# A change to a kernel

A Trainium2 kernel in Tile for eight cores. Each change is traced through the code before it is run; then its result is given, and at the end why.

## The inputs

From the reference program:

~~~python
D_MODEL = 1024
BATCH = 1
SEQ = 512
DEPTH = 2
N_META = 16
BLOCK = 128
WINDOW = 128
ATT_HEADS = 8
ATT_KV_HEADS = 2
HEAD_DIM = 64
SSM_HEADS = 16
SSM_HEAD_DIM = 64
SSM_INNER = SSM_HEADS * SSM_HEAD_DIM
SSM_GROUPS = 2
SSM_STATE = 64
SSM_CONV = 4
CONF_DIM = D_MODEL
CONF_KERNEL = 31
D_FF = 4 * D_MODEL
EPS = 1e-6
LN_EPS = 1e-5
Q_W = ATT_HEADS * HEAD_DIM
KV_W = ATT_KV_HEADS * HEAD_DIM
BC_W = SSM_GROUPS * SSM_STATE
XBC_W = SSM_INNER + 2 * BC_W
S_Q = Q_W
S_K = S_Q + KV_W
S_V = S_K + KV_W
S_Z = S_V + SSM_INNER
S_XBC = S_Z + XBC_W
IN_W = S_XBC + SSM_HEADS
MIX_W = Q_W + SSM_INNER
N_EVEN = (DEPTH + 1) // 2
N_ODD = DEPTH // 2
FRONT_PAD = BLOCK - N_META
kernel_name = "hybrid_swa_ssd_conformer_trunk"
~~~

The reference program's inputs, by name, type and shape, before any split over the cores:

~~~text
x: bfloat16 [1, 512, 1024]
meta_tokens: bfloat16 [16, 1024]
mix_norm_even: bfloat16 [1, 1024]
w_in: bfloat16 [1, 1024, 3088]
ssm_conv_w: bfloat16 [1, 4, 1280]
ssm_conv_b: bfloat16 [1, 1280]
dt_bias: bfloat16 [1, 16]
a_log: bfloat16 [1, 16]
d_skip: bfloat16 [1, 16]
ssm_norm_w: bfloat16 [1, 1024]
q_norm: bfloat16 [1, 64]
k_norm: bfloat16 [1, 64]
sinks: bfloat16 [1, 8]
w_out: bfloat16 [1, 1536, 1024]
mix_norm_odd: bfloat16 [1, 1024]
pw1_w: bfloat16 [1, 1024, 2048]
pw1_b: bfloat16 [1, 2048]
dw_w: bfloat16 [1, 31, 1024]
dw_b: bfloat16 [1, 1024]
ln_g: bfloat16 [1, 1024]
ln_b: bfloat16 [1, 1024]
pw2_w: bfloat16 [1, 1024, 1024]
pw2_b: bfloat16 [1, 1024]
mlp_norm: bfloat16 [2, 1024]
w_up: bfloat16 [2, 1024, 4096]
w_down: bfloat16 [2, 4096, 1024]
~~~

## The kernel

This version passes the check below. Parts that the changes do not touch are left out, as marked.

~~~python
import numpy as np
import ml_dtypes
import concourse.bass as bass
from concourse import mybir
BF = mybir.dt.bfloat16
F32 = mybir.dt.float32
AF = mybir.ActivationFunctionType
OP = mybir.AluOpType
AX = mybir.AxisListType
EPS = 1e-6
LN_EPS = 1e-5
NEG = -1e30
ALL = ("core_a", "core_b", "hbm")
G8 = [list(range(8))]
def input_shard_spec():
    return {
        "dt_bias": (None, ALL),
        "a_log": (None, ALL),
        "d_skip": (None, ALL),
        "sinks": (None, ALL),
        "ssm_norm_w": (None, ALL),
        "w_out": (None, None, ALL),
# ... lines 23 to 33 left out
C_ID, C_TRI, C_SEL, C_DIST = 0, 128, 256, 512
D_M1, D_CUR, D_PREV, D_M2, D_M0 = 0, 17, 145, 273, 290
D_TC, D_TP, D_TM = 435, 563, 691
D_END = 963
C_END = C_DIST + D_END
BIG = 1e30
def _consts():
# ... lines 41 to 64 left out
    c[:, C_DIST:C_END] = d
    return c.astype(ml_dtypes.bfloat16)
R_CWX, R_CWB, R_CBX, R_CBB, R_SN, R_QK, R_GO, R_GM = 0, 4, 8, 9, 10, 11, 12, 13
R_BA, R_BG, R_DWB, R_LNG, R_LNB, R_P2B, R_DW = 15, 16, 17, 18, 19, 20, 21
DBG = False
class Half:
    pass
def kernel(tc, ins, outs):
    nc = tc.nc
    out = outs[0]
    V, S, T, P, D = nc.vector, nc.scalar, nc.tensor, nc.gpsimd, nc.sync
# ... lines 76 to 81 left out
    def grp(pid):
        return pid // 4
    from contextlib import ExitStack
    with ExitStack() as es:
        W = es.enter_context(tc.sbuf_pool(name="wts", bufs=1))
        K = es.enter_context(tc.sbuf_pool(name="keep", bufs=1))
        X = es.enter_context(tc.sbuf_pool(name="tmp", bufs=2))
        RX = es.enter_context(tc.sbuf_pool(name="rx", bufs=3))
        PM = es.enter_context(tc.psum_pool(name="pm", bufs=3))
        PY = es.enter_context(tc.psum_pool(name="py", bufs=1))
        PA = es.enter_context(tc.psum_pool(name="pa", bufs=2))
        PS = es.enter_context(tc.psum_pool(name="ps", bufs=2))
        def dbg(name, ap, shape, dt):
            if DBG:
                t = nc.dram_tensor("dbg_" + name, list(shape), dt)
                nc.sync.dma_start(out=t[tuple(slice(None) for _ in shape)], in_=ap)
        def after(later, earlier, sync=False):
            cls = mybir.DependencyClass.Sync if sync else mybir.DependencyClass.NoSync
            tc.add_manual_dep(later.ins, earlier.ins.name, mybir.DependencyInfo(cls, mybir.DependencyReason.DATA), reason="order")
        xt = K.tile([80, 1024], BF, name="xt", tag="EB")
# ... lines 102 to 105 left out
        ct = W.tile([128, C_END], BF, name="ct")
        S.dma_start(out=ct[:, 0:256], in_=ctab[:, 0:256])
        gT = K.tile([128, 8], BF, name="gT")
        S.dma_start(out=gT[:], in_=ins["mix_norm_even"][0].rearrange("(k p) -> p k", p=128))
        dw_in = K.tile([31, 128], BF, name="dw_in")
        S.dma_start(out=dw_in[:], in_=ins["dw_w"][0])
        ident = ct[:, C_ID:C_ID + 128]
        tri = ct[:, C_TRI:C_TRI + 128]
        cg = W.tile([128, 2, 128], BF, name="cg")
        ones, blk64 = cg[:, 0, :], cg[:, 1, :]
        V.memset(ones, 1.0)
        e01 = W.tile([128, 2, 2], BF, name="e01")
# ... lines 118 to 120 left out
        sel2 = W.tile([16, 2, 128], F32, name="sel2")
# ... lines 122 to 124 left out
        ec = K.tile([128, 4], F32, name="ec")
# ... lines 126 to 128 left out
        def power(o, i, scale, p, bias=None):
            S.activation(o, i, AF.Ln, scale=scale, bias=ec[0:i.shape[0], 0:1] if bias is None else bias)
            return S.activation(o, o, AF.Exp, scale=p)
        zw = K.tile([128, 512], BF, name="zw")
        V.memset(zw[:], 0.0)
        def warm(n, behind=None, cols=512):
            wps = PA.tile([128, 512], F32, name="at", tag="at")
            for i in range(n):
                m = T.matmul(wps[:, 0:cols], lhsT=zw[:, 0:128], rhs=zw[:, 0:cols], start=True, stop=True)
                if i == 0 and behind is not None:
                    after(m, behind)
        beats = []
        def beat(f):
            def g(*a, **k):
                m = f(*a, **k)
                beats.append(m)
                return m
            return g
        def fill(n, cols=256):
            for m in beats:
                warm(n, m, cols)
            beats.clear()
        warm(12)
        win = W.tile([128, 8, 578], BF, name="win", tag="win")
        wi = ins["w_in"][0].rearrange("(k p) c -> p k c", p=128)
        g_s = grp(pid_s)
        offs = [(0, 768 + pid_s * 128, 128), (128, 1792 + pid_s * 128, 128), (256, 2816 + g_s * 64, 64),
                (320, 2944 + g_s * 64, 64), (384, pid_s * 64, 64), (448, 512 + g_s * 64, 64),
                (512, 640 + g_s * 64, 64), (576, 3072 + pid_s * 2, 2)]
        def load_win(idx, gate=None):
            for o, src, w in [offs[i] for i in idx]:
                d = D.dma_start(out=win[:, :, o:o + w], in_=wi[:, :, bass.ds(src, w)])
                if gate is not None:
                    after(d, gate, sync=True)
            return d
        load_win((4, 5, 6, 7))
        junk = K.tile([80, 1024], BF, name="junk", tag="EA")
        ssx = K.tile([80, 4], F32, name="ssx")
        S.activation(junk[:, 0:560], xt[:, 0:560], AF.Square, accum_out=ssx[:, 0:1])
        V.scalar_tensor_tensor(junk[:, 560:], xt[:, 560:], 1.0, xt[:, 560:], OP.mult, OP.mult, accum_out=ssx[:, 1:2])
        V.tensor_scalar(ssx[:, 2:3], ssx[:, 1:2], 1.0 / 1024, EPS, OP.mult, OP.add)
        power(ssx[:, 3:4], ssx[:, 0:1], 1.0 / 1024, -0.5, bias=ssx[:, 2:3])
        dgx = K.tile([80, 2, 80], BF, name="dgx")
        V.tensor_scalar(dgx[:, 0, :], ident[0:80, 0:80], ssx[:, 3:4], None, OP.mult)
        V.scalar_tensor_tensor(dgx[:, 1, :], ident[0:80, 0:80], ssx[:, 3:4], dgx[:, 0, :], OP.mult, OP.subtract)
        up = [PM.tile([128, 4, 80], F32, name="up", tag="mm") for _ in range(2)]
        for k in range(8):
            for lo in range(2):
                m_up = T.matmul(up[k // 4][:, k % 4, :], lhsT=xt[:, k * 128:(k + 1) * 128], rhs=dgx[:, lo, :], start=lo == 0, stop=lo == 1)
        fl = [K.tile([128, 8, 32], BF, name=f"fl{i}") for i in range(2)]
        uT = [K.tile([128, 8, 272], BF, name="uTA", tag="partA"), K.tile([128, 8, 256], BF, name="uTB", tag="partB")]
        warm(8, m_up)
        def gain_k(j, n):
            return gT[:, 4 * j:4 * j + 4].unsqueeze(2).to_broadcast([128, 4, n])
        for i in range(2):
            for j in range(2):
                v_up = V.tensor_tensor(fl[i][:, 4 * j:4 * j + 4, :], up[j][:, :, 32 * i:32 * i + 32], gain_k(j, 32), OP.mult)
        for j in range(2):
            V.tensor_tensor(uT[0][:, 4 * j:4 * j + 4, 0:16], up[j][:, :, 64:80], gain_k(j, 16), OP.mult)
        turn = []
        def in_turn(trigger):
            if turn:
                after(trigger, turn[-1])
            turn.append(trigger)
        def ag(stream, dst, src, pattern="R p f -> S p R f", kind="repeat", rows=None):
            dsts = [dst] + ([rows[0]] if rows else [])
            with tc.collective(replica_groups=G8, shared_outs=dsts, sems=len(dsts), stream=stream) as cc:
                inc = cc.remote_dma_broadcast_einops(dst, src, remote_sem=cc.sems[0], **{kind: pattern})
                in_turn(cc.last_trigger)
                cc.wait_inc(cc.sems[0], inc, acquire=[dst], expected_ns=0)
                if rows:
                    inc = cc.remote_dma_broadcast_einops(rows[0], rows[1](), remote_sem=cc.sems[1], repeat="R p f -> S (R p) f")
                    in_turn(cc.last_trigger)
                    cc.wait_inc(cc.sems[1], inc, acquire=[rows[0]])
        H = []
# ... lines 204 to 217 left out
        prm = K.tile([64, 128], BF, name="prm")
        cw = ins["ssm_conv_w"][0]
        cb = ins["ssm_conv_b"]
        sp = K.tile([128, 8], BF, name="sp")
        tb = K.tile([128, 2], F32, name="tb")
# ... lines 223 to 225 left out
            (sp[:, 4:5], ins["sinks"][0:1, :].to_broadcast([128, 1])),
            (sp[:, 5:7], ins["d_skip"][0:1, :].to_broadcast([128, 2])),
            (prm[R_QK:R_QK + 1, 0:64], ins["q_norm"][:, :]),
            (prm[R_QK:R_QK + 1, 64:128], ins["k_norm"][:, :]),
            (prm[R_SN:R_SN + 1, :], ins["ssm_norm_w"][:, :]),
            (prm[R_GO:R_GO + 1, :], ins["mix_norm_odd"][:, :]),
            (prm[R_GM:R_GM + 2, :], ins["mlp_norm"][:, :]),
        ]:
            P.dma_start(out=o, in_=src)
        def bc_cols(t, n):
            return t[:, 1024:1280].rearrange("k (s g d) -> k g s d", s=2, g=2)[:, bass.ds(g_s, 1)]
        D.dma_start(out=prm[R_CWX:R_CWX + 4, :], in_=cw[:, bass.ds(pid_s * 128, 128)])
        D.dma_start(out=prm[R_CWB:R_CWB + 4, :].rearrange("k (s d) -> k s d", s=2), in_=bc_cols(cw, 4)[:, 0])
        D.dma_start(out=prm[R_CBX:R_CBX + 1, :], in_=cb[:, bass.ds(pid_s * 128, 128)])
        D.dma_start(out=prm[R_CBB:R_CBB + 1, :].rearrange("k (s d) -> k s d", s=2), in_=bc_cols(cb, 1)[:, 0])
        D.dma_start(out=tb[:], in_=ptab[bass.ds(pid_s, 1), :].to_broadcast([128, 2]))
        load_win((2, 3))
        load_win((1,), v_up)
        D.dma_start(out=ct[:, 256:], in_=ctab[:, 256:])
        z_load = load_win((0,), v_up)
        xr = K.tile([128, 4, 128], BF, name="xr")
        xm = K.tile([16, 128], BF, name="xm")
        prm_late = [
            (R_BA, 1, ins["pw1_b"][:, bass.ds(pid_s * 128, 128)]),
            (R_BG, 1, ins["pw1_b"][:, bass.ds(pid_s * 128 + 1024, 128)]),
            (R_DWB, 1, ins["dw_b"][:, :]), (R_LNG, 1, ins["ln_g"][:, :]), (R_LNB, 1, ins["ln_b"][:, :]),
            (R_P2B, 1, ins["pw2_b"][:, :]),
        ]
        prm2 = K.tile([6, 128], BF, name="prm2")
        woa = W.tile([64, 8, 128], BF, name="woa")
        wos = W.tile([128, 8, 128], BF, name="wos")
        wup = [W.tile([128, 8, 512], BF, name="wup0"), None]
        wdn = [W.tile([128, 4, 1024], BF, name=f"wdn{i}") for i in range(2)]
        wp1 = W.tile([128, 8, 256], BF, name="wp1")
        wp2 = W.tile([128, 8, 128], BF, name="wp2")
        p1 = ins["pw1_w"][0].rearrange("(k p) c -> p k c", p=128)
        def load_mlp(L, i):
            for j in range(4):
                L.append(D.dma_start(out=wup[i][:, 2 * j:2 * j + 2, :], in_=ins["w_up"][i, j * 256:j * 256 + 256, :].rearrange("(k p) f -> p k f", p=128)))
            for j in range(4):
                L.append(D.dma_start(out=wdn[i][:, j:j + 1, :], in_=ins["w_down"][i, j * 128:j * 128 + 128, :].rearrange("(m p) f -> p m f", p=128)))
        def late_loads():
            L = []
# ... lines 269 to 282 left out
            for j in range(2):
                k = slice(4 * j, 4 * j + 4)
                L.append(D.dma_start(out=wp2[:, k, :], in_=ins["pw2_w"][0].rearrange("(k p) d -> p k d", p=128)[:, k, :]))
            return L
        def paced(L, depth, gate=None):
            for i, d in enumerate(L):
                if i >= depth:
                    after(d, L[i - depth], sync=True)
                elif gate is not None:
                    after(d, gate, sync=True)
        spf = K.tile([128, 8], F32, name="spf")
        after(V.tensor_copy(spf[:, 0:4], sp[:, 0:4]), v_up)
        na = K.tile([128, 2], F32, name="na")
        S.activation(na[:], spf[:, 2:4], AF.Exp)
        V.tensor_scalar(na[:], na[:], -1.0, None, OP.mult)
        pp = PS.tile([128, 64], BF, name="pp", tag="sd")
        T.transpose(pp[:, 0:15], prm[0:15, :], ident[0:15, 0:15])
        pc = K.tile([128, 24], F32, name="pc")
        after(V.tensor_copy(pc[:, 0:15], pp[:, 0:15]), v_up)
        def col(r):
            return pc[:, r:r + 1]
        V.tensor_scalar(pc[0:64, R_QK:R_QK + 1], pc[0:64, R_QK:R_QK + 1], 0.125, None, OP.mult)
        cdx = K.tile([128, 9, 128], BF, name="cdx")
        for i in (4, 5, 6, 7, 0, 1, 2, 3):
            cdx_last = V.tensor_scalar(cdx[:, i, :], ident, col(R_CWX + i), None, OP.mult)
        after(V.tensor_copy(spf[:, 4:5], sp[:, 4:5]), v_up)
        after(V.tensor_tensor(cdx[:, 8, :].rearrange("p (h d) -> p h d", h=2), ident.rearrange("p (h d) -> p h d", h=2),
                              sp[:, 5:7].unsqueeze(2).to_broadcast([128, 2, 64]), OP.mult), v_up)
        bias = K.tile([128, D_END], BF, name="bias")
        neg = K.tile([128, 128], BF, name="neg")
        after(V.tensor_scalar(neg[:], tri, 1.0, -NEG, OP.subtract, OP.mult), v_up)
        def make_bias(kT_op):
            after(V.tensor_scalar(bias[:], ct[:, C_DIST:C_END], tb[:, 0:1], None, OP.mult), kT_op)
            for o in (D_M1, D_M2, D_M0):
                V.tensor_copy(bias[:, o + 16:o + 17], sp[:, 4:5])
            sk = K.tile([32, 1], F32, name="sk")
            V.tensor_tensor(sk[:], spf[0:32, 4:5], ident[0:32, 16:17], OP.mult)
            V.tensor_scalar(bias[0:32, D_TM:D_TM + 272], bias[0:32, D_TM:D_TM + 272], sk[:], None, OP.add)
        pc2 = K.tile([128, 6], F32, name="pc2")
        dwd = K.tile([128, 31, 128], BF, name="dwd")
        gl = K.tile([128, 30 + 528], BF, name="gl")
        V.memset(gl[:, 0:30], 0.0)
        def conv_taps():
            pw = PS.tile([128, 64], BF, name="pp", tag="sd")
            T.transpose(pw[:, 0:31], dw_in[:], ident[0:31, 0:31])
            cf = K.tile([128, 31], F32, name="cf")
            after(V.tensor_copy(cf[:], pw[:, 0:31]), v_up)
            for k in range(31):
                t = (V if k < 15 else P).tensor_scalar(dwd[:, k, :], ident, cf[:, k:k + 1], None, OP.mult)
                if k < 15:
                    after(t, cdx_last)
            return [t]
        conv_taps()
        xraw = K.tile([128, 3 + 528], BF, name="xraw")
        braw = K.tile([128, 3 + 528], BF, name="braw")
        V.memset(xraw[:, 0:3], 0.0)
        V.memset(braw[:, 0:3], 0.0)
        kT = K.tile([64, 528], BF, name="kT")
        kM = K.tile([64, 17], BF, name="kM")
        V.memset(kM[:, 16:17], 0.0)
        vt = K.tile([128, 5, 128], BF, name="vt")
        P.memset(vt[:, :, 64:128], 1.0)
        P.memset(vt[0:32, 0, 0:64], 0.0)
        st = K.tile([64, 128], F32, name="st")
        def residual():
            hp = PM.tile([128, 528], BF, name="hp", tag="mm")
            T.transpose(hp[:, 0:16], xm[:], ident[0:16, 0:16])
            for b in range(4):
                T.transpose(hp[:, 16 + b * 128:144 + b * 128], xr[:, b, :], ident)
            for h in H:
                h.h = X.tile([128, h.nt], F32, name=f"h0{h.s}", tag="hx" + h.s)
                S.copy(h.h[:], hp[:, h.t0:h.t0 + h.nt])
        def sigmoid_of(e, o):
            S.activation(o, e, AF.Exp, scale=-1.0)
            S.activation(o, o, AF.Ln, bias=1.0)
            return S.activation(o, o, AF.Exp, scale=-1.0)
        def silu_from(ps, outs_, n, fbias, nm):
            c = X.tile([128, 272], F32, name="c" + nm, tag="sc", bufs=4)[:, 0:n]
            e = X.tile([128, 272], F32, name="e" + nm, tag="se", bufs=4)[:, 0:n]
            if fbias is None:
                V.tensor_scalar(c, ps, -43.0, None, OP.max)
            else:
                V.tensor_scalar(c, ps, fbias, -43.0, OP.add, OP.max)
            yield
            S.activation(e, c, AF.Exp, scale=-1.0)
            yield
            S.activation(e, e, AF.Ln, bias=1.0)
            yield
            S.activation(e, e, AF.Exp, scale=-1.0)
            for o, (p0, p1_) in outs_:
                V.tensor_tensor(o, c[p0:p1_], e[p0:p1_], OP.mult)
        def proj(h, o):
            nt, u = h.nt, uT[h.i]
            ps = PM.tile([128, 272], F32, name="mm", tag="mm")
            for k in range(8):
                m = T.matmul(ps[:, 0:nt], lhsT=win[:, k, o:o + 128], rhs=u[:, k, :], start=k == 0, stop=k == 7)
            return ps[:, 0:nt]
        def stage_qk(h):
            nt, u, s = h.nt, uT[h.i], h.s
            nb = len(h.blk)
            ps = proj(h, 384)
            sq = X.tile([128, 272], BF, name="sq", tag="sq")
            S.activation(sq[:, 0:nt], ps, AF.Square)
            yield
            ms = PA.tile([128, 512], F32, name="at", tag="at")[:, 0:nt]
            beat(T.matmul)(ms, lhsT=blk64, rhs=sq[:, 0:nt], start=True, stop=True)
            rq = X.tile([128, 272], F32, name="rq", tag="rq")
            power(rq[:, 0:nt], ms, 1.0, -0.5)
            yield
            h.qT = K.tile([64, 272], BF, name="qT" + s)
            V.scalar_tensor_tensor(h.qT[:, 0:nt], ps[0:64], pc[0:64, R_QK:R_QK + 1], rq[0:64, 0:nt], OP.mult, OP.mult)
            kT_op = V.scalar_tensor_tensor(kT[:, h.t0:h.t0 + nt], ps[64:128], pc[64:128, R_QK:R_QK + 1], rq[64:128, 0:nt], OP.mult, OP.mult)
            if h.i == 0:
                V.tensor_copy(kM[:, 0:16], kT[:, 0:16])
                h.kT_op = kT_op
        def stage_vdt(h):
            nt, u, s = h.nt, uT[h.i], h.s
            nb = len(h.blk)
            h.dt = K.tile([128, 3, 2], F32, name="dt" + s)
            h.ahl = K.tile([128, 3, 4], BF, name="ahl" + s)
            if h.i == 0:
                V.memset(h.dt[:, 0, :], 0.0)
            pvt = PM.tile([128, 512], F32, name="mm", tag="mm")
# ... lines 406 to 416 left out
            e1 = X.tile([128, 3, 2], F32, name="e1", tag="e1")[:, 0:nb, :]
# ... lines 418 to 422 left out
            ad = X.tile([128, 3, 2], F32, name="ad", tag="ad")[:, 0:nb, :]
# ... lines 424 to 426 left out
        def stage_bc(h):
            nt, u, s = h.nt, uT[h.i], h.s
            nb = len(h.blk)
            ps = proj(h, 256)
            S.copy(braw[:, 3 + h.t0:3 + h.t0 + nt], ps)
        def stage_x(h):
            nt, u, s = h.nt, uT[h.i], h.s
            nb = len(h.blk)
            ps = proj(h, 128)
            S.copy(xraw[:, 3 + h.t0:3 + h.t0 + nt], ps)
        def stage_sconv(h, part):
            nt, s = h.nt, h.s
            if part == "b":
                h.Bt = K.tile([64, 272], BF, name="Bt" + s)
                h.Ct = K.tile([64, 272], BF, name="Ct" + s)
                outs_, c0, raw, b = [(h.Bt[:, 0:nt], (0, 64)), (h.Ct[:, 0:nt], (64, 128))], 4, braw, R_CBB
            else:
                h.xs = K.tile([128, 272], BF, name="xs" + s)
                outs_, c0, raw, b = [(h.xs[:, 0:nt], (0, 128))], 0, xraw, R_CBX
            ps = PM.tile([128, 272], F32, name="mm", tag="mm")[:, 0:nt]
            for k in range(4):
                T.matmul(ps, lhsT=cdx[:, c0 + k, :], rhs=raw[:, h.t0 + k:h.t0 + k + nt], start=k == 0, stop=k == 3)
            yield from silu_from(ps, outs_, nt, col(b), part + s)
        def stage_z(h):
            nt, s = h.nt, h.s
            ps = proj(h, 0)
            h.sz = K.tile([128, 272], F32, name="sz" + s)
            yield from silu_from(ps, [(h.sz[:, 0:nt], (0, 128))], nt, None, "z" + s)
        def stage_att(h):
            s, nt = h.s, h.nt
            nb = len(h.blk)
            nm = K.tile([128, 3], BF, name="nm" + s)
            for c, (o, L) in enumerate(h.blk):
# ... lines 460 to 464 left out
                elif b == 1:
                    pieces, bo = [(kM[:], 17), (kc, 128)], D_M1
                else:
                    pieces, bo = [(kc, 128), (kT[:, h.t0 + o - 128:h.t0 + o], 128), (kM[:], 17)], D_CUR
                n = sum(x[1] for x in pieces)
                sc = PA.tile([128, 512], F32, name="at", tag="at")
                T.matmul(sc[0:L, 0:n], lhsT=ident[0:L, 0:L], rhs=bias[0:L, bo:bo + n], start=True, stop=True)
                f = 0
                for kk, m in pieces:
                    beat(T.matmul)(sc[0:L, f:f + m], lhsT=q, rhs=kk, start=False, stop=True, skip_group_check=True)
                    f += m
                V.tensor_reduce(nm[0:L, c:c + 1], sc[0:L, 0:n], AX.X, OP.max, negate=True)
                yield
            sm = PA.tile([128, 512], F32, name="at", tag="at")
            if h.i == 0:
                T.matmul(sm[0:17, 0:nt], lhsT=ident[0:17, 0:17], rhs=bias[0:17, D_TM:D_TM + 272], start=True, stop=True)
            else:
                T.matmul(sm[0:17, 0:nt].rearrange("p (c f) -> p c f", c=2), lhsT=ident[0:17, 0:17],
                         rhs=bias[0:17, D_TM + 144:D_TM + 272].unsqueeze(1).to_broadcast([17, 2, 128]), start=True, stop=True)
            T.matmul(sm[0:17, 0:nt], lhsT=kM[:], rhs=h.qT[:, 0:nt], start=False, stop=True, skip_group_check=True)
            slots = []
            for c, (o, L) in enumerate(h.blk):
# ... lines 487 to 491 left out
            sT = PA.tile([128, 512], F32, name="at", tag="at")
            if h.i == 0:
                T.matmul(sT[:, 0:384], lhsT=ident, rhs=bias[:, D_TC - 128:D_TC + 256], start=True, stop=True)
            else:
                T.matmul(sT[:, 0:512].rearrange("p (c f) -> p c f", c=2), lhsT=ident,
                         rhs=bias[:, D_TC:D_TC + 256].unsqueeze(1).to_broadcast([128, 2, 256]), start=True, stop=True)
            for i, (c, o, p) in enumerate(slots):
                k0 = h.t0 + o - 128 * p
                beat(T.matmul)(sT[:, i * 128:i * 128 + 128], lhsT=kT[:, k0:k0 + 128], rhs=h.qT[:, o:o + 128],
                         start=False, stop=True, skip_group_check=True)
            yield
            f = 0
            for c, (o, L) in enumerate(h.blk):
                npc = min(h.b0 + c, 2)
                beat(T.matmul)(sm[0:17, o:o + L], lhsT=nm[0:L, c:c + 1].to_broadcast([L, 17]), rhs=ident[0:L, 0:L],
                         start=False, stop=True, skip_group_check=True)
                if npc:
                    T.matmul(sT[:, f:f + 128 * npc].rearrange("p (c f) -> p c f", c=npc), lhsT=nm[:, c:c + 1].to_broadcast([128, 128]),
                             rhs=ident.unsqueeze(1).to_broadcast([128, npc, 128]), start=False, stop=True, skip_group_check=True)
                    f += 128 * npc
            pT = X.tile([128, 512], BF, name="pT", tag="pT")
            pM = X.tile([32, 272], BF, name="pM", tag="pM")
# ... lines 514 to 516 left out
            ov = PA.tile([128, 512], F32, name="at", tag="at")
            T.matmul(ov[:, 0:nt], lhsT=vt[0:17, 0, :], rhs=pM[0:17, 0:nt], start=True, stop=True)
            for i, (c, o, p) in enumerate(slots):
                beat(T.matmul)(ov[:, o:o + 128], lhsT=vt[:, h.b0 + c - p, :], rhs=pT[:, i * 128:i * 128 + 128],
                         start=False, stop=True, skip_group_check=True)
            rr = X.tile([64, 272], F32, name="rr", tag="rr")
            S.activation(rr[:, 0:nt], ov[64:128, 0:nt], AF.Ln)
            S.activation(rr[:, 0:nt], rr[:, 0:nt], AF.Exp, scale=-1.0)
            yield
            h.att = K.tile([64, 272], BF, name="att" + s)
            V.tensor_tensor(h.att[:, 0:nt], ov[0:64, 0:nt], rr[:, 0:nt], OP.mult)
            h.rxa = K.tile([64, 8, h.nt], BF, name="rxa" + s)
# ... lines 529 to 531 left out
        def stage_decay(h):
            cum = PS.tile([128, 512], F32, name="sd", tag="sd")
# ... lines 534 to 536 left out
            for g in [[0], [1, 2]] if h.i == 0 else [[0, 1]]:
                nc_ = len(g)
                L = h.blk[g[0]][1]
# ... lines 540 to 542 left out
                else:
                    bct = PA.tile([128, 512], F32, name="at", tag="at")[:, 0:512]
                bc = bct.rearrange("p (c h l) -> p c h l", c=nc_, h=2)
                cbp = cum[:, 8 * len(h.decay):]
                for lo in range(2):
                    T.matmul(cbp[0:L, 0:2 * nc_].rearrange("p (c h) -> p c h", c=nc_), lhsT=tri[0:L, 0:L],
                             rhs=h.ahl[0:L, c0:c0 + nc_, 2 * lo:2 * lo + 2], start=not todo and lo == 0, stop=True, skip_group_check=True)
                for i in range(nc_):
                    for hd in range(2):
                        for lo in range(2):
                            T.matmul(bc[:, i, hd, :], lhsT=h.ahl[0:L, c0 + i, 2 * lo + hd:2 * lo + hd + 1].to_broadcast([L, 128]),
                                     rhs=tri[0:L, 0:L], start=L == 128 and i + hd + lo == 0, stop=True, skip_group_check=True)
                nac = X.tile([128, 4], F32, name="nac", tag=f"nac{L}")
                V.tensor_scalar(nac[0:L, 0:2 * nc_], cbp[0:L, 0:2 * nc_], -1.0, None, OP.mult)
                E = K.tile([128, nc_, 2, L], F32, name=f"E{L}" + s, tag=("E16" if L == 16 else "EA" if h.i == 0 else "EB"))
                Ec = K.tile([64, nc_, 2, L], F32, name=f"Ec{L}" + s)
                h.decay[c0] = (E, Ec)
                S.activation(Ec, bc[0:64], AF.Exp)
                todo.append((L, nc_, bc, nac, E))
            yield
            for L, nc_, bc, nac, E in todo:
                for i in range(nc_):
                    T.matmul(bc[0:L, i], lhsT=ident[0:L, 0:L], rhs=neg[0:L, 0:L].unsqueeze(1).to_broadcast([L, 2, L]),
                             start=False, stop=True, skip_group_check=True)
                for i in range(nc_):
                    for hd in range(2):
                        S.activation(E[0:L, i, hd, :], bc[0:L, i, hd, :], AF.Exp, bias=nac[0:L, 2 * i + hd:2 * i + hd + 1])
        def stage_ssd(h):
            s, nt = h.s, h.nt
            y = PY.tile([128, 512], F32, name="y", tag="y")
            T.matmul(y[:, 0:nt], lhsT=cdx[:, 8, :], rhs=h.xs[:, 0:nt], start=True, stop=True)
            groups = [[0], [1, 2]] if h.i == 0 else [[0, 1]]
            for g in groups:
                nc_ = len(g)
                L = h.blk[g[0]][1]
                o0 = h.blk[g[0]][0]
                c0 = g[0]
                first = h.i == 0 and c0 == 0
                E, Ec = h.decay[c0]
                tp = PS.tile([128, 2, 256], BF, name="sd", tag="sd")
                for i in range(nc_):
                    o = o0 + i * L
                    T.transpose(tp[0:L, i, 128:192], h.Bt[:, o:o + L], ident[0:64, 0:64])
                    T.transpose(tp[0:L, i, 0:128], h.xs[:, o:o + L], ident)
                cbp = PS.tile([128, 512], F32, name="sd", tag="sd")
                for i in range(nc_):
                    o = o0 + i * L
                    T.matmul(cbp[0:L, i * 128:i * 128 + L], lhsT=h.Bt[:, o:o + L], rhs=h.Ct[:, o:o + L], start=True, stop=True)
                xdt = K.tile([128, nc_, 2, 64], BF, name=f"xdt{L}" + s)
                dtb = h.dt[0:L, c0:c0 + nc_, :].unsqueeze(3).to_broadcast([L, nc_, 2, 64])
                V.tensor_tensor(xdt[0:L], tp[0:L, 0:nc_, 0:128].rearrange("p c (h d) -> p c h d", h=2), dtb, OP.mult)
                Bk = K.tile([128, nc_, 64], BF, name=f"Bk{L}" + s)
                S.copy(Bk[0:L], tp[0:L, 0:nc_, 128:192])
                xw = K.tile([128, nc_, 2, 64], BF, name=f"xw{L}" + s)
                V.tensor_tensor(xw[0:L], xdt[0:L], E[0:L, :, :, L - 1:L].to_broadcast([L, nc_, 2, 64]), OP.mult)
                Wt = K.tile([128, nc_, 2, L], BF, name=f"Wt{L}" + s)
                V.tensor_tensor(Wt[0:L], E[0:L], cbp[0:L, 0:256].rearrange("p (c l) -> p c l", c=2)[:, 0:nc_, 0:L].unsqueeze(2).to_broadcast([L, nc_, 2, L]), OP.mult)
                yield
                if not first:
                    CE = K.tile([64, nc_, 2, L], BF, name="CE" + s)
                    V.tensor_tensor(CE, Ec, h.Ct[:, o0:o0 + nc_ * L].rearrange("p (c l) -> p c l", c=nc_).unsqueeze(2).to_broadcast([64, nc_, 2, L]), OP.mult)
                yield
                sp_ = PS.tile([128, 512], F32, name="sd", tag="sd")
                for i in range(nc_):
                    T.matmul(sp_[0:64, i * 128:i * 128 + 128], lhsT=Bk[0:L, i, :], rhs=xw[0:L, i].rearrange("p h d -> p (h d)"), start=True, stop=True)
                for i in range(nc_):
                    o = o0 + i * L
                    for hd in range(2):
                        pr = slice(hd * 64, hd * 64 + 64)
                        T.matmul(y[pr, o:o + L], lhsT=xdt[0:L, i, hd, :], rhs=Wt[0:L, i, hd, :], start=False, stop=True, skip_group_check=True)
                yield
                for i in range(nc_):
                    o = o0 + i * L
                    if not first:
                        for hd in range(2):
                            pr = slice(hd * 64, hd * 64 + 64)
                            T.matmul(y[pr, o:o + L], lhsT=self_sb[0][:, pr], rhs=CE[:, i, hd, :], start=False, stop=True, skip_group_check=True)
                    if first:
                        V.tensor_copy(st[:], sp_[0:64, 0:128])
# ... lines 622 to 625 left out
                    if not (h.i == 1 and i == nc_ - 1):
                        sb = X.tile([64, 128], BF, name="sb", tag="sb")
# ... lines 628 to 630 left out
            yz = K.tile([128, 272], F32, name="yz" + s)
            V.tensor_tensor(yz[:, 0:nt], y[:, 0:nt], h.sz[:, 0:nt], OP.mult)
            h.mx = K.tile([128, 272], BF, name="mx" + s)
            S.mul(h.mx[:, 0:nt], yz[:, 0:nt], col(R_SN))
            h.rxs = RX.tile([128, 8, nt], BF, name="rxs" + s, tag="rx" + s)
# ... lines 636 to 638 left out
        def ssq_rows(src, n, nm, behind=None):
            mid = mids.pop(nm, "")
            def make():
                sq = X.tile([128, 272], BF, name="sq", tag="sq")
                S.activation(sq[:, 0:n], src, AF.Square)
                go(mid)
                ps = PS.tile([128, 512], F32, name="sd", tag="sd") if nm[0] == "y" else PA.tile([128, 512], F32, name="at", tag="at")
                m = T.matmul(ps[0:1, 0:n], lhsT=ones[:, 0:1], rhs=sq[:, 0:n], start=True, stop=True)
                if behind is not None:
                    after(m, behind)
                pay = K.tile([1, n], BF, name="py" + nm)
                S.copy(pay[:], ps[0:1, 0:n])
                return pay[:]
            rx = K.tile([8, n], BF, name="ry" + nm)
            return rx, make
        def row_power(rx, n, lhsT, scale, p, tag):
            ps = PA.tile([128, 512], F32, name="at", tag="at")
            T.matmul(ps[:, 0:n], lhsT=lhsT, rhs=rx[:, 0:n], start=True, stop=True)
            rb = X.tile([128, 272], F32, name=tag, tag=tag)
            power(rb[:, 0:n], ps[:, 0:n], scale, p)
            return rb
        def send_h(h, pay, nm, behind=None):
            n = pay.shape[1]
            h.rx = RX.tile([128, 8, n], BF, name="rh" + nm, tag="rx" + h.s)
            h.rq, make = ssq_rows(h.h[:], n, nm, behind)
            ag(h.s, h.rx[:], pay[:], rows=(h.rq[:], make))
        def stage_wout(h):
            nt = h.nt
            pa = PM.tile([128, 272], F32, name="mm", tag="mm")[:, 0:nt]
# ... lines 668 to 674 left out
            for g in range(2):
                ps.append(PM.tile([128, 272], F32, name="mm", tag="mm")[:, 0:nt])
# ... lines 677 to 679 left out
        def stage_fin(h, nm, gain, behind=None):
# ... lines 681 to 684 left out
            hg = X.tile([128, 272], F32, name="hg", tag="hg")[:, 0:nt]
            V.tensor_scalar(hg, h.h[:], gain, None, OP.mult)
            V.tensor_tensor(rb[1][:, 0:nt], rb[1][:, 0:nt], ps[1], OP.mult)
            pay = K.tile([128, nt], BF, name="ph" + nm)
# ... lines 689 to 692 left out
        def psum_mm(i):
            pool, tag = ((PM, "mm"), (PS, "sd"), (PY, "y"), (PM, "mm"), (PS, "sd"))[i % 5]
            return pool.tile([128, 512], F32, name=tag, tag=tag)
        def stage_up(h, layer, n, behind=None):
            ms = range(4)
            h.a = X.tile([128, 4, 272], BF, name="a", tag="a")
            a = h.a
            for m in ms:
                ps = psum_mm(m)[:, 0:n]
                for k in range(8):
                    mu = T.matmul(ps, lhsT=wup[layer][:, k, m * 128:(m + 1) * 128], rhs=h.rx[:, k, :], start=k == 0, stop=k == 7)
                    h.up_last = mu
                    if k == 0 and m == ms[0] and behind is not None:
                        after(mu, behind)
                rl = X.tile([128, 272], F32, name="rl", tag="rl")
                if m % 2 == 0:
                    S.activation(rl[:, 0:n], ps, AF.Relu)
                    S.activation(a[:, m, 0:n], rl[:, 0:n], AF.Square)
                else:
                    V.tensor_scalar(rl[:, 0:n], ps, 0.0, None, OP.max)
                    V.tensor_tensor(a[:, m, 0:n], rl[:, 0:n], rl[:, 0:n], OP.mult)
                yield
        def stage_down(h, layer, n, nm):
            a = h.a
            part = K.tile([128, 8, n], BF, name="part" + nm, tag="part" + h.s)
            for d in range(8):
# ... lines 719 to 721 left out
                if d % 2 == 0:
                    S.copy(part[:, d, :], ps)
                else:
                    V.tensor_copy(part[:, d, :], ps)
                if d < 7:
                    yield
            h.rbs = row_power(h.rq, n, ones[0:8, :], 1.0 / 1024, -1.0, "rb0")
            h.red = RX.tile([128, 8, n], BF, name="red" + nm, tag="rx" + h.s)
            ag(h.s, h.red[:], part[:], "R p S f -> S p R f", "rearrange")
        def stage_res(h, n, nm, gain, nm2):
            red, rbs = h.red, h.rbs
            hg = X.tile([128, 272], F32, name="hg", tag="hg")[:, 0:n]
            S.mul(hg, h.h[:], gain)
            t = X.tile([128, 272], F32, name="t", tag="t")
            ps = psum_mm(0)[:, 0:n]
            for r in range(8):
                h.red_last = T.matmul(ps, lhsT=ident, rhs=red[:, r, :], start=r == 0, stop=r == 7)
            V.tensor_tensor(t[:, 0:n], ps, rbs[:, 0:n], OP.mult)
            pay = K.tile([128, n], BF, name="ph" + nm2)
            h.pay_op = V.scalar_tensor_tensor(pay[:], t[:, 0:n], gain, hg, OP.mult, OP.add)
            hn = X.tile([128, n], F32, name="hm" + nm, tag="hx" + h.s)
# ... lines 743 to 746 left out
        def col2(r):
            return pc2[:, r - R_BA:r - R_BA + 1]
        def conf_params():
            pp2 = PS.tile([128, 64], BF, name="pp2", tag="sd")
            T.transpose(pp2[:, 0:6], prm2[:], ident[0:6, 0:6])
            V.tensor_copy(pc2[:, 0:6], pp2[:, 0:6])
        def stage_conf1(h):
# ... lines 754 to 756 left out
            pg = PM.tile([128, 272], F32, name="mm", tag="mm")[:, 0:n]
# ... lines 758 to 761 left out
            gg = X.tile([128, 272], F32, name="gg", tag="gg")[:, 0:n]
# ... lines 763 to 765 left out
            pa = PM.tile([128, 272], F32, name="mm", tag="mm")[:, 0:n]
            for k in range(8):
                T.matmul(pa, lhsT=wp1[:, k, 0:128], rhs=h.rx[:, k, :], start=k == 0, stop=k == 7)
            aa = X.tile([128, 272], F32, name="aa", tag="aa")[:, 0:n]
            V.tensor_tensor(aa, pa, rbs[:, 0:n], OP.mult)
            th = X.tile([128, 272], F32, name="eg", tag="th")[:, 0:n]
            sigmoid_of(gg, th)
            V.scalar_tensor_tensor(gl[:, 30 + h.t0:30 + h.t0 + n], aa, col2(R_BA), th, OP.add, OP.mult)
        def stage_conv(h):
            ps = PM.tile([128, 272], F32, name="mm", tag="mm")[:, 0:256]
            t1 = (16, 272)[h.i]
            for k in range(31):
                T.matmul(ps, lhsT=dwd[:, k, :], rhs=gl[:, t1 + k:t1 + k + 256], start=k == 0, stop=k == 30)
                if k in (10, 20):
                    yield
            h.c = K.tile([128, 256], BF, name="c" + h.s)
            V.tensor_scalar(h.c[:], ps, col2(R_DWB), None, OP.add)
            sq = X.tile([128, 272], BF, name="sq", tag="sq")
            S.activation(sq[:, 0:256], ps, AF.Square, bias=col2(R_DWB))
            yield
            pst = PS.tile([128, 512], F32, name="sd", tag="sd")
            T.matmul(pst[0:2, 0:256], lhsT=e01[:, 0, :], rhs=h.c[:], start=True, stop=False)
            T.matmul(pst[0:2, 0:256], lhsT=e01[:, 1, :], rhs=sq[:, 0:256], start=False, stop=True)
            pay = K.tile([2, 256], F32, name="pl" + h.s)
            rx = K.tile([16, 256], F32, name="rl" + h.s)
# ... lines 791 to 793 left out
        def stage_ln(h):
            rx = h.rxl
            pm = PA.tile([128, 512], F32, name="at", tag="at")
# ... lines 797 to 799 left out
            m2 = X.tile([128, 272], F32, name="rb1", tag="rb1")[:, 0:256]
            S.activation(m2, pm[:, 0:256], AF.Square)
            t = X.tile([128, 272], F32, name="gg", tag="gg")[:, 0:256]
# ... lines 803 to 807 left out
            th = X.tile([128, 272], F32, name="el", tag="th")[:, 0:256]
# ... lines 809 to 813 left out
            sv = K.tile([128, 256], BF, name="sv" + h.s)
            V.tensor_tensor(sv[:], t, th, OP.mult)
            h.rxc = RX.tile([128, 8, 256], BF, name="rxc" + h.s, tag="rx" + h.s)
            ag(h.s, h.rxc[:], sv[:], "R p f -> S p R f")
        def stage_conf2(h, nm, gain):
            o = 16 if h.i == 0 else 0
            h0 = h.h[:, o:o + 256]
            hg = X.tile([128, 272], F32, name="hg", tag="hg")[:, 0:256]
            V.tensor_scalar(hg, h0, col2(R_P2B), gain, OP.add, OP.mult)
            ps = PM.tile([128, 272], F32, name="mm", tag="mm")[:, 0:256]
            for r in range(8):
                h.pw2_last = T.matmul(ps, lhsT=wp2[:, r, :], rhs=h.rxc[:, r, :], start=r == 0, stop=r == 7)
            pay = K.tile([128, 256], BF, name="ph" + nm)
            h.pay_op = V.scalar_tensor_tensor(pay[:], ps, gain, hg, OP.mult, OP.add)
            hn = X.tile([128, 256], F32, name="hc" + h.s, tag="hx" + h.s)
            V.scalar_tensor_tensor(hn[:], ps, col2(R_P2B), h0, OP.add, OP.add)
            h.h = hn
            dbg("h3" + h.s, h.h[:], [128, 256], F32)
            send_h(h, pay, nm)
        def stage_turn(h):
            hl = K.tile([128, 2, 256], BF, name="hl" + h.s)
            V.tensor_copy(hl[:, 0, :], h.h[:])
            V.tensor_tensor(hl[:, 1, :], h.h[:], hl[:, 0, :], OP.subtract)
            h.hT = hT = K.tile([128, 2, 128], F32, name="hT" + h.s)
            h.rc = rc = K.tile([128, 2], F32, name="rc" + h.s)
            ps = PA.tile([128, 512], F32, name="at", tag="at")
            yield
            for b in range(2):
                for lo in range(2):
                    T.matmul(ps[:, b * 128:b * 128 + 128], lhsT=hl[:, lo, b * 128:b * 128 + 128], rhs=ident, start=lo == 0, stop=lo == 1)
                T.matmul(ps[:, 256 + b:257 + b], lhsT=h.rq[:, b * 128:b * 128 + 128], rhs=ones[0:8, 0:1], start=True, stop=True)
            V.tensor_copy(hT[:], ps[:, 0:256].rearrange("p (b d) -> p b d", b=2))
            power(rc[:], ps[:, 256:258], 1.0 / 1024, -1.0)
        def stage_last(h):
            h.last = []
            reds = RX.tile([128, 2, 8, 128], BF, name="rd" + h.s, tag="rx" + h.s)
            for b in range(2):
                part = K.tile([128, 8, 128], BF, name=f"pt{b}{h.s}", tag=f"pt{b}")
                for c in range(2):
                    ps = psum_mm(2 * b + c)
                    for m in range(4):
                        T.matmul(ps[:], lhsT=h.a[:, m, b * 128:b * 128 + 128], rhs=wdn[1][:, m, c * 512:c * 512 + 512], start=m == 0, stop=m == 3)
                    (S.copy if c == 0 else V.tensor_copy)(part[:, 4 * c:4 * c + 4, :], ps[:].rearrange("p (r d) -> p r d", r=4))
                    if c == 0:
                        yield
# ... lines 859 to 862 left out
        def stage_out(h):
            ros = RX.tile([128, 2, 8, 128], BF, name="ro" + h.s, tag="rx" + h.s)
            for b, red, hT, rc in h.last:
                ps = PA.tile([128, 512], F32, name="at", tag="at")
                for r in range(8):
                    h.red_last = T.matmul(ps[:, 0:128], lhsT=ident, rhs=red[:, r, :], start=r == 0, stop=r == 7)
                fo = K.tile([128, 128], BF, name=f"fo{b}{h.s}")
                V.scalar_tensor_tensor(fo[:], ps[:, 0:128], rc[:, b:b + 1], hT[:, b, :], OP.mult, OP.add)
# ... lines 871 to 875 left out
        A, B = H
        def loads():
            L = late_loads()
            paced(L, 3)
            wup[1] = None
            h_loads.append(L)
        def loads1():
            wup[1] = W.tile([128, 8, 512], BF, name="wup1", tag="win")
            L2 = []
            load_mlp(L2, 1)
            paced(h_loads[0][-1:] + L2, 1)
        h_loads = []
        mids = {}
        made = {
            "qk": stage_qk, "vdt": stage_vdt, "bc": stage_bc, "x": stage_x, "z": stage_z,
            "b": lambda h: stage_sconv(h, "b"), "sx": lambda h: stage_sconv(h, "x"),
            "dec": stage_decay, "att": stage_att, "ssd": stage_ssd, "wout": stage_wout,
            "fin": lambda h: stage_fin(h, "1" + h.s, col(R_GM)),
            "up0": lambda h: stage_up(h, 0, h.nt), "dn0": lambda h: stage_down(h, 0, h.nt, "1" + h.s),
            "res": lambda h: stage_res(h, h.nt, "1" + h.s, col(R_GO), "2" + h.s),
            "conf": stage_conf1, "conv": stage_conv, "ln": stage_ln,
            "pw": lambda h: stage_conf2(h, "3" + h.s, pc[:, R_GM + 1:R_GM + 2]),
            "turn": stage_turn, "up1": lambda h: stage_up(h, 1, 256), "last": stage_last, "out": stage_out,
            "bias": lambda h: make_bias(h.dt_op), "load": lambda h: loads(), "load1": lambda h: loads1(),
            "resid": lambda h: residual(), "par": lambda h: conf_params(),
        }
        live = {}
        def go(script):
            for w in script.split():
                w, _, n = w.partition("*")
                for _ in range(int(n or 1)):
                    if w not in live:
                        live[w] = made[w[:-1]]({"A": A, "B": B}[w[-1]]) or iter(())
                    next(live[w], None)
        PE, ACT, DVE = mybir.EngineType.PE, mybir.EngineType.Activation, mybir.EngineType.DVE
        with tc.manual_schedule(engines={PE, ACT, DVE}):
            go("qkA bcA qkA xA bA qkA bA qkB sxA bA sxA bA vdtA sxA vdtA bA sxA vdtA biasA")
            go("decA bcB attA qkB xB decA attA qkB loadA")
            go("zA attA vdtB zA attA zA zA ssdA bB ssdA vdtB ssdA sxB attA bB ssdA sxB vdtB attA bB sxB decB bB sxB attA decB bB")
            go("ssdA sxB ssdA ssdA zB attB ssdA zB attB zB ssdA zB ssdA residA load1A attB ssdB")
            go("ssdB attB woutA ssdB attB ssdB attB ssdB parA")
            go("woutA ssdB woutA finA")
            go("woutB woutB up0A up0A woutB finB up0A up0A")
            go("dn0A*8 up0B up0B resA up0B up0B dn0B*3 confA dn0B*5")
            go("confA confA confA resB convA convA convA confB convA confB confB lnA confB lnA lnA lnA lnA convB*4")
            go("pwA lnB lnB turnA up1A turnA up1A lnB up1A lnB up1A lnB lastA*2 pwB turnB lastA*2 turnB up1B*2 outA*2 up1B*2 lastB*4 outB*2")
~~~

## The check

Each version is built for the chip and then run in the instruction-level simulator with its race detector on. The run must end, and the outputs must be finite and agree with the reference within bounds. A version can fail by a data race, a semaphore race, a deadlock, NaN or inf, wrong values, a read of memory that it has not written, or a refusal by the build. The simulator fills memory that was never written with NaN and refuses most reads of bytes that still belong to an earlier tile. Tile gives a tile its slot at its first write; tiles of one tag take their slots in the order in which the code first writes them, while other ready work may be reordered; a deadlock over slots is found when the kernel is built. The race detector takes semaphore waits and drains, with what follows from them, as order. Queue order serves between TensorE's matmuls and transposes, except in the row-tile case below; on another engine it does not order a compute instruction's write after an earlier compute instruction's read, whatever the distance. It also counts as data races, when nothing orders them, two engines on one PSUM bank and 32-partition quadrant, reads included; two matmuls from different row tiles of one tiling mode into one bank and quadrant; and two Pool instructions in which different Q7 cores both read or both write the same 16 partitions, the cores being counted from each operand's start partition. A wait on an engine's compute instruction covers its earlier compute instructions. Most reads of SBUF or PSUM bytes last written under another tensor's name are refused, padding included.

## Change 1, to the kernel above

~~~diff
--- before.py
+++ after.py
@@ -161,7 +161,7 @@
                 if gate is not None:
                     after(d, gate, sync=True)
             return d
-        load_win((4, 5, 6, 7))
+        load_win((7, 6, 2, 3, 1))
         junk = K.tile([80, 1024], BF, name="junk", tag="EA")
         ssx = K.tile([80, 4], F32, name="ssx")
         S.activation(junk[:, 0:560], xt[:, 0:560], AF.Square, accum_out=ssx[:, 0:1])
@@ -239,10 +239,9 @@
         D.dma_start(out=prm[R_CBX:R_CBX + 1, :], in_=cb[:, bass.ds(pid_s * 128, 128)])
         D.dma_start(out=prm[R_CBB:R_CBB + 1, :].rearrange("k (s d) -> k s d", s=2), in_=bc_cols(cb, 1)[:, 0])
         D.dma_start(out=tb[:], in_=ptab[bass.ds(pid_s, 1), :].to_broadcast([128, 2]))
-        load_win((2, 3))
-        load_win((1,), v_up)
+        load_win((4, 5), v_up)
+        load_win((0,), v_up)
         D.dma_start(out=ct[:, 256:], in_=ctab[:, 256:])
-        z_load = load_win((0,), v_up)
         xr = K.tile([128, 4, 128], BF, name="xr")
         xm = K.tile([16, 128], BF, name="xm")
         prm_late = [
@@ -327,12 +326,15 @@
             T.transpose(pw[:, 0:31], dw_in[:], ident[0:31, 0:31])
             cf = K.tile([128, 31], F32, name="cf")
             after(V.tensor_copy(cf[:], pw[:, 0:31]), v_up)
-            for k in range(31):
-                t = (V if k < 15 else P).tensor_scalar(dwd[:, k, :], ident, cf[:, k:k + 1], None, OP.mult)
-                if k < 15:
-                    after(t, cdx_last)
-            return [t]
-        conv_taps()
+            for k in range(15, 31):
+                P.tensor_scalar(dwd[:, k, :], ident, cf[:, k:k + 1], None, OP.mult)
+            def rest():
+                for k in range(15):
+                    V.tensor_scalar(dwd[:, k, :], ident, cf[:, k:k + 1], None, OP.mult)
+                    if k % 3 == 2:
+                        yield
+            return rest
+        taps = conv_taps()
         xraw = K.tile([128, 3 + 528], BF, name="xraw")
         braw = K.tile([128, 3 + 528], BF, name="braw")
         V.memset(xraw[:, 0:3], 0.0)
@@ -377,6 +379,12 @@
             for k in range(8):
                 m = T.matmul(ps[:, 0:nt], lhsT=win[:, k, o:o + 128], rhs=u[:, k, :], start=k == 0, stop=k == 7)
             return ps[:, 0:nt]
+        ycur = [None]
+        def new_y():
+            ycur[0] = PY.tile([128, 512], F32, name="y", tag="y")
+            T.matmul(ycur[0][:, 0:512], lhsT=zw[:, 0:128], rhs=zw[:, 0:512], start=True, stop=True, skip_group_check=True)
+        def fill():
+            T.matmul(ycur[0][:, 272:512], lhsT=zw[:, 0:128], rhs=zw[:, 0:240], start=False, stop=True, skip_group_check=True)
         def stage_qk(h):
             nt, u, s = h.nt, uT[h.i], h.s
             nb = len(h.blk)
@@ -569,8 +577,8 @@
                         S.activation(E[0:L, i, hd, :], bc[0:L, i, hd, :], AF.Exp, bias=nac[0:L, 2 * i + hd:2 * i + hd + 1])
         def stage_ssd(h):
             s, nt = h.s, h.nt
-            y = PY.tile([128, 512], F32, name="y", tag="y")
-            T.matmul(y[:, 0:nt], lhsT=cdx[:, 8, :], rhs=h.xs[:, 0:nt], start=True, stop=True)
+            y = ycur[0]
+            T.matmul(y[:, 0:nt], lhsT=cdx[:, 8, :], rhs=h.xs[:, 0:nt], start=False, stop=True, skip_group_check=True)
             groups = [[0], [1, 2]] if h.i == 0 else [[0, 1]]
             for g in groups:
                 nc_ = len(g)
@@ -896,6 +904,7 @@
             "conf": stage_conf1, "conv": stage_conv, "ln": stage_ln,
             "pw": lambda h: stage_conf2(h, "3" + h.s, pc[:, R_GM + 1:R_GM + 2]),
             "turn": stage_turn, "up1": lambda h: stage_up(h, 1, 256), "last": stage_last, "out": stage_out,
+            "taps": lambda h: taps(), "newy": lambda h: new_y(),
             "bias": lambda h: make_bias(h.dt_op), "load": lambda h: loads(), "load1": lambda h: loads1(),
             "resid": lambda h: residual(), "par": lambda h: conf_params(),
         }
@@ -904,17 +913,19 @@
             for w in script.split():
                 w, _, n = w.partition("*")
                 for _ in range(int(n or 1)):
+                    if w == "f":
+                        fill()
+                        continue
                     if w not in live:
                         live[w] = made[w[:-1]]({"A": A, "B": B}[w[-1]]) or iter(())
                     next(live[w], None)
         PE, ACT, DVE = mybir.EngineType.PE, mybir.EngineType.Activation, mybir.EngineType.DVE
         with tc.manual_schedule(engines={PE, ACT, DVE}):
-            go("qkA bcA qkA xA bA qkA bA qkB sxA bA sxA bA vdtA sxA vdtA bA sxA vdtA biasA")
-            go("decA bcB attA qkB xB decA attA qkB loadA")
-            go("zA attA vdtB zA attA zA zA ssdA bB ssdA vdtB ssdA sxB attA bB ssdA sxB vdtB attA bB sxB decB bB sxB attA decB bB")
-            go("ssdA sxB ssdA ssdA zB attB ssdA zB attB zB ssdA zB ssdA residA load1A attB ssdB")
-            go("ssdB attB woutA ssdB attB ssdB attB ssdB parA")
-            go("woutA ssdB woutA finA")
+            go("newyA vdtA bcA vdtA xA tapsA tapsA bA vdtA tapsA bA decA sxA bA decA bA qkA tapsA sxA bcB sxA qkA sxA tapsA ssdA vdtB qkA")
+            go("biasA ssdA ssdA xB ssdA bB vdtB loadA attA bB sxB ssdA attA bB sxB vdtB ssdA attA bB sxB ssdA attA zA ssdA sxB attA")
+            go("decB ssdA attA zA decB attA zA zA ssdA newyB residA load1A qkB zB ssdB qkB zB ssdB qkB zB zB ssdB attB attB")
+            go("attB ssdB woutA attB ssdB ssdB attB parA attB")
+            go("woutA woutA finA")
             go("woutB woutB up0A up0A woutB finB up0A up0A")
             go("dn0A*8 up0B up0B resA up0B up0B dn0B*3 confA dn0B*5")
             go("confA confA confA resB convA convA convA confB convA confB confB lnA confB lnA lnA lnA lnA convB*4")
~~~

### Trace

1. Hunks in order.
 - First `load_win`: now pieces 7, 6, 2, 3, 1 of `win` on queue D.
 - Later loads: pieces 4, 5 and then 0, gated on `v_up`; the name `z_load` disappears.
 - `conv_taps`: Pool keeps taps 15..30. Taps 0..14 of `dwd` move to a generator `rest` on VectorE.
 - `new_y`, `ycur` and a second `fill`: the PY bank (tag "y", one slot) is zeroed by a matmul.
 - `stage_ssd`: `y = ycur[0]`, first matmul `start=False`.
 - `made` and `go`: entries "taps" and "newy", word "f".
 - Script: the first five `go` lines are reordered, which affects the slots of PM (3), PA (2), PS (2), PY (1), tag "win" (1) and the order of collectives.

2. Pieces of `win`. Index 7 fills columns 576:578, 6 fills 512:576, 2 and 3 fill 256:384, 1 fills 128:256, 4 and 5 fill 384:512, and 0 fills 0:128. All eight are still loaded, each before the first `go`. `proj(h, 384)`, `proj(h, 256)`, `proj(h, 128)` and `proj(h, 0)` each read columns written earlier in the code. The gate `v_up` needs `up` and `gT`, which need `xt` and `ident` but no part of `win`, so queue D cannot wait on itself. The load of `ct[:, 256:]` stays behind gated loads, as it already was behind piece 1. `make_bias` reads it later.

3. Removed name. Does anything read `z_load`? No printed line does. Part of `late_loads` is left out, so this closes only for the printed code.

4. Taps. `rest` yields at k = 2, 5, 8, 11, 14. The first trip writes taps 0..2, the third 6..8, the fifth 12..14 before its yield. The first `go` line holds `tapsA` five times, so all 15 are written. `convA` comes seven lines later. `cf` is one K tile whose only writer precedes both users, and Pool and VectorE write disjoint `dwd` slices. Closed.

5. The name `fill`. The new definition replaces `fill(n, cols)`. No printed line calls the old one, and no script contains the word "f". Left-out lines are not judged.

6. Accumulation in `y`. `new_y` writes all 512 columns on 128 partitions with `start=True`. The Trainium skill's PSUM page says that such a matmul clears the bits of its bank and quadrants, then overwrites and sets them, and that a matmul without the flag adds where the bit is set. `zw` was memset to 0.0, so the bank holds finite zeros with the bits set. `cdx[:, 8, :]` with `start=False` then adds onto 0, and the later `y[pr, ...]` matmuls add onto that sum. The result is the same sum as before. The new matmul contracts 128 rows, like the one it precedes, and one PY tile is exactly one 2 KiB bank.

7. Which `y` does each half take? `y = ycur[0]` runs on the first `ssdA`, after `newyA`, and on the first `ssdB`, after `newyB`. Does `newyB` reach PY before A is finished? Calls of `ssdA`: one in line 1, seven in line 2, two in line 3, ten in all, and ten in the old script. The printed yields give three per group, six for A. Part of the per-chunk loop is left out; ten calls fit one yield for each of three chunks. `newyB` follows the tenth call. With that count `yz`, the last reader of A's bank, is already traced, so PE waits on a VectorE instruction that needs nothing later.

8. Is `h.sz` ready for `yz`? `silu_from` has three yields, so four `zA` calls: one near the end of line 2, then "zA", "zA zA" in line 3, all before the tenth `ssdA`. For B, four `zB` precede the third `ssdB` of six. Closed on the same count.

9. Producers of the moved stages.
 - `vdtA` three times before `decA`; `bA` and `sxA` four times before the first `ssdA`; `decA` twice before it.
 - `qkA` three times before the first `attA`, with `biasA` between; its argument `h.dt_op` belongs to `vdtA`, which is done.
 - `bcB` and `xB` precede `bB` and `sxB`; `vdtB` reaches three before `decB`; `decB` twice and `qkB` three times precede their users in `ssdB` and `attB`.
 - Counts match the old script: `attA` 7, `attB` 6, `ssdB` 6, `woutA` 3.

10. PM, three slots. In the reordered lines only `qk` and `wout` keep a tile past the call that takes it; `vdt`, `bc`, `x`, `b`, `sx`, `z` and `resid` read theirs in the same call. At the `vdtB` near the end of line 1 the tile of `qkA` and `pvt` of B are live, two tiles. In line 3 `qkB` is live beside one passing `zB`. After the first `woutA` only PA, PS and PY tiles are taken until the next `woutA`. No overflow.

11. PA, two slots. The fourth `attA` takes `sm` and `sT`. Between it and the fifth come `zA`, `ssdA`, `sxB`, none of which takes PA. `decB` then takes one for `bct`, and the sixth `attA` at most one for `ov`: two live, which fits. The second `decB` frees `bct`. For B, `sm` and `sT` are live from the third `attB` to the fourth, with `ssdB` and `woutA` between; the printed part of `stage_wout` takes PM only.

12. PS, two slots. `cum` of A lives between the two `decA`, where only `sxA` and `bA` run. At the first `decB` at most `sp_` of A is live, so `cum` is the second tile. `tp` and `cbp` are read within their own call. `parA` follows the sixth `ssdB`. It fits.

13. Slot "win". `load1A` is now traced before `qkB` and `zB`, which still read `win`, while `wup1` shares its single slot. Can the DMA overwrite live weights, or lock? The slot is given at the first write and the release of `win` depends on all its accessors, including the later `proj` calls, so the DMA waits for them. A lock would need `qkB` or `zB` to wait on those DMAs. They need `uT`, pieces 4, 5 and 0 of `win`, PM slots and, for `qkB`, a PA slot; queue D is not in `engines={PE, ACT, DVE}`. `wup[1]` is first read by `up1A`, far later. The load is only later.

14. X slots. "sc" and "se" have four; at most `bB`, `sxB` and `zA` overlap. Closed.

15. Collectives. `attA` still precedes `ssdA`. For B the sixth `ssdB` now precedes the last `attB`, so the two gathers swap in `turn`. All cores run the same order, the destinations `rxs` and `rxa` differ, and `woutB` follows both. The trigger of `ssdB` needs nothing from `attB`, so the chain has no cycle.

16. Weighing. No fault was found. The riskiest new access is the `wup1` load traced ahead of readers of `win`; it closes because release depends on every accessor and no reader waits on D's new loads. Next is the `start=False` sum, closed by the full-bank `start=True` in `new_y`. What remains is left-out yields and names. The forecast is a pass.

Verdict before the run: it passes the check (chance of passing: 80 in 100).

### Result

The version passed the check.

## Why change 1 passed

A near version deadlocked:

~~~text
concourse.bass_interp.DeadlockException: Deadlock detected!
Tile wup1_763 (needed by I-764, InstDMACopy from kernel.py::263) is waiting for a slot of tag 'win' of pool 'wts' (bufs=1); all of that tag's slots are held by win_159.
Tile at_667 (needed by I-668, InstMatmult from kernel.py::502) is waiting for a slot of tag 'at' (without tag= or offset=, a tile's tag is its name) of pool 'pa' (bufs=2); all of that tag's slots are held by at_648, at_664.
If the tiles on a line above must be live at the same time, raise bufs= for their tag or give some of them another tag.
[cut]
~~~

From that version to this one:

~~~diff
--- before.py
+++ after.py
@@ -923,6 +923,6 @@
         with tc.manual_schedule(engines={PE, ACT, DVE}):
             go("newyA vdtA bcA vdtA xA tapsA tapsA bA vdtA tapsA bA decA sxA bA decA bA qkA tapsA sxA bcB sxA qkA sxA tapsA ssdA vdtB qkA")
-            go("biasA ssdA ssdA xB ssdA bB vdtB loadA attA bB sxB ssdA attA bB sxB vdtB ssdA attA bB sxB ssdA decB attA zA ssdA sxB attA")
-            go("decB ssdA attA zA attA zA zA ssdA newyB residA load1A qkB zB ssdB qkB zB ssdB qkB zB zB ssdB attB attB")
+            go("biasA ssdA ssdA xB ssdA bB vdtB loadA attA bB sxB ssdA attA bB sxB vdtB ssdA attA bB sxB ssdA attA zA ssdA sxB attA")
+            go("decB ssdA attA zA decB attA zA zA ssdA newyB residA load1A qkB zB ssdB qkB zB ssdB qkB zB zB ssdB attB attB")
             go("attB ssdB woutA attB ssdB ssdB attB parA attB")
             go("woutA woutA finA")
~~~

The near version broke in the two-slot PSUM pool `PA = es.enter_context(tc.psum_pool(name="pa", bufs=2))`, tag "at".

The fourth `attA` takes `sm` and `sT` in one call, so both slots are held until their last readers, which run in the fifth. `decB` takes one "at" tile for `bct` and holds it across its `yield`: the second `decB` still does `T.matmul(bc[0:L, i], ...)` and the Exp reads. The passing script puts `decB` after the fifth `attA`: `attA zA ssdA sxB attA`, then `decB ssdA attA zA decB attA`. While `bct` lives, the sixth `attA` adds only `ov`, two tiles.

The near version has `decB attA zA ssdA sxB attA` after the third `attA`, so `bct` was live when the fourth asked for `sm` and `sT`, three tiles for two slots. The message says `at_667` waits while `at_648` and `at_664` hold the tag. Line 502 works out as the `sT[:, 0:384]` matmul, so the holders are likely `bct` and `sm`. The second `decB` that would free `bct` comes later on the same manually scheduled PE. The `wup1_763` line is likely only downstream: `win` cannot be released until later `qkB` and `zB` have read it.

The rules that tiles of one tag take their slots in the order of the code and that a deadlock over slots is found at build come from the stated check; what closes the cycle here is the manual order on PE, with `bct` freed only by the second `decB` behind the waiting matmul, and the message shows the wait over the two slots.

On a chip. No chip run of this version is shown, and a pass in the simulator leaves that open.

The trace in hindsight. The forecast was right. Step 11 decided it: it counted `sm` and `sT` from the fourth `attA`, saw only `zA`, `ssdA`, `sxB` before the fifth, and found `bct` plus `ov` to be two. The recounted script totals agree: `attA` 7, `attB` 6, `ssdA` 10, `ssdB` 6, `woutA` 3. 

Step 16 ranked the `wup1` load and the `start=False` sum as riskiest, while the near version broke in PA; by steps 11 and 12 PA and PS both run with two of two slots taken. Step 1 is loose: the diff replaces six `go` lines with five. The pass settles in the simulator the left-out doubts of steps 3, 5 and 7: `z_load`, the old `fill`, and the yields inside the `stage_ssd` chunk loop. Step 11 also rested on a left-out yield after the exponentials, which seven `attA` calls fit.

To carry over. When a manual schedule is reordered, list for each PSUM tag which tiles stay live across a stage's `yield`, and add the most tiles any stage run in that interval holds at once in one call. It is best to keep the sum within `bufs`; where it exceeds it, the call that frees the held tile must not lie behind the one that waits on the same manually scheduled engine.
